# A change to a kernel

A Trainium2 kernel in Tile. Each change is traced through the code before it is run; then its result is given, and at the end why.

## The inputs

From the reference program:

~~~python
D_MODEL = 2048
BATCH = 1
SEQ = 256
DEPTH = 2
N_MIXERS = 2
N_SSM_LAYERS = (DEPTH + 1) // 2
N_ATTN_LAYERS = DEPTH // 2
SSM_EXPAND = 2
D_INNER = SSM_EXPAND * D_MODEL
SSM_HEAD_DIM = 64
SSM_HEADS = D_INNER // SSM_HEAD_DIM
SSM_GROUPS = 8
SSM_STATE = 128
CONV_WIDTH = 4
CHUNK = 128
CONV_DIM = D_INNER + 2 * SSM_GROUPS * SSM_STATE
IN_PROJ_DIM = D_INNER + CONV_DIM + SSM_HEADS
ATTN_GROUPS = ((128, 1), (512, 4), (2048, 16))
N_ATTN_GROUPS = len(ATTN_GROUPS)
HEADS_PER_GROUP = 16
ATTN_HEAD_DIM = 64
ATTN_WIDTH = HEADS_PER_GROUP * ATTN_HEAD_DIM
QKV_DIM = 3 * N_ATTN_GROUPS * ATTN_WIDTH
D_FF = 4 * D_MODEL
EPS = 1e-5
kernel_name = "hybrid_ssd_dilated_alibi_trunk"
_drawn_inputs = setup_inputs
def setup_inputs(seed: int = 0) -> dict:
    key = jax.random.key(seed)
    ks = jax.random.split(key, 20)
    f32 = jnp.float32
    nS, nA, L = N_SSM_LAYERS, N_ATTN_LAYERS, DEPTH
    def normal(k, shape, scale):
        return jax.random.normal(k, shape, f32) * scale
    x = jax.random.normal(ks[0], (BATCH, SEQ, D_MODEL), f32)
    norm_mix = 1.0 + normal(ks[1], (L, D_MODEL), 0.02)
    norm_mlp = 1.0 + normal(ks[2], (L, D_MODEL), 0.02)
    ssm_w_in = normal(ks[3], (nS, D_MODEL, IN_PROJ_DIM), D_MODEL ** -0.5)
    ssm_conv_w = normal(ks[4], (nS, CONV_WIDTH, CONV_DIM), CONV_WIDTH ** -0.5)
    ssm_conv_b = normal(ks[5], (nS, CONV_DIM), 0.02)
    dt0 = jnp.exp(jax.random.uniform(ks[6], (nS, SSM_HEADS), f32,
                                     math.log(1e-3), math.log(1e-1)))
    ssm_dt_bias = dt0 + jnp.log(-jnp.expm1(-dt0))
    ssm_a_log = jnp.log(jax.random.uniform(ks[7], (nS, SSM_HEADS), f32, 1.0, 16.0))
    ssm_d = 1.0 + normal(ks[8], (nS, SSM_HEADS), 0.02)
    ssm_norm_w = 1.0 + normal(ks[9], (nS, D_INNER), 0.02)
    ssm_w_out = normal(ks[10], (nS, D_INNER, D_MODEL), D_INNER ** -0.5)
    attn_w_qkv = normal(ks[11], (nA, D_MODEL, QKV_DIM), D_MODEL ** -0.5)
    attn_w_o = normal(ks[12], (nA, ATTN_WIDTH, D_MODEL), ATTN_WIDTH ** -0.5)
    mlp_w1 = normal(ks[13], (L, D_MODEL, D_FF), D_MODEL ** -0.5)
    mlp_w2 = normal(ks[14], (L, D_FF, D_MODEL), D_FF ** -0.5)
    final_norm = 1.0 + normal(ks[15], (D_MODEL,), 0.02)
    return {"x": x, "norm_mix": norm_mix, "norm_mlp": norm_mlp,
            "ssm_w_in": ssm_w_in, "ssm_conv_w": ssm_conv_w, "ssm_conv_b": ssm_conv_b,
            "ssm_dt_bias": ssm_dt_bias, "ssm_a_log": ssm_a_log, "ssm_d": ssm_d,
            "ssm_norm_w": ssm_norm_w, "ssm_w_out": ssm_w_out,
            "attn_w_qkv": attn_w_qkv, "attn_w_o": attn_w_o,
            "mlp_w1": mlp_w1, "mlp_w2": mlp_w2, "final_norm": final_norm}
def setup_inputs(seed=0):
    import zlib
    import numpy as np
    out = dict(_drawn_inputs(seed))
    spreads = {}
    factors = {'norm_mlp': 2.763, 'ssm_d': 5.63, 'ssm_norm_w': 3.545, 'final_norm': 2.749}
    for name, (base, spread) in spreads.items():
        noise = np.random.default_rng([zlib.crc32(name.encode()), seed]).standard_normal(out[name].shape)
        drawn = base * np.exp(spread * noise) if base else spread * noise
        out[name] = __import__('jax').numpy.asarray(drawn.astype(out[name].dtype))
    for name, factor in factors.items():
        out[name] = (out[name] * factor).astype(out[name].dtype)
    return out
~~~

## The kernel

This version passes the check below. Parts that the changes do not touch are left out, as marked.

~~~python
import math
from contextlib import ExitStack
import concourse.bass as bass
import concourse.tile as tile
from concourse import mybir
from concourse._compat import with_exitstack
F32 = mybir.dt.float32
F32R = mybir.dt.float32r
AF = mybir.ActivationFunctionType
ALU = mybir.AluOpType
AX = mybir.AxisListType
P = 128
S = 256
NH = S // P
D = 2048
KT = D // P
EPS = 1e-5
G = 8
HG = 8
HD = 64
NHEAD = G * HG
GW = HG * HD
CW = 4
NVEC = 2 * P + NHEAD + 34 + G * 6 * (CW + 1)
AG = 3
AH = 16
NHP = AH // 2
DILATION = (1, 4, 16)
WINDOW = (128, 512, 2048)
FAR = 3.0e38
DFF = 4 * D
FC = 8
LOOKAHEAD = 3
def alibi_slope(g, h):
    n = AG * AH
    return float(2.0 ** (-8.0 * (g * AH + h + 1) / n))
def unit_plan():
    plan = []
    pairs = {3: (0, 1), 5: (2, 3)}
    for g in range(G):
        plan += [("in", g, u) for u in range(6)]
        if g == 0:
            plan.append(("dt",))
        plan += [("in", g, u) for u in range(6, 10)]
        if g in pairs:
            plan += [("out", gg, j) for j in range(4) for gg in pairs[g]]
    for gs in ((4, 5), (6,), (7,)):
        plan += [("out", gg, j) for j in range(4) for gg in gs]
    plan += mlp_plan(0)
    for hp in range(NHP):
        plan += [("qk", hp, u) for u in range(6)] + [("v", hp, u) for u in range(4)]
    plan += [("o", kq, j) for kq in range(2) for j in range(4)]
    plan += mlp_plan(1)
    return plan
CHUNK_ORDER = ("U0 U1 P1 U2 P2 U3 U4 P5 D20 D21 P3 U5 U6 P6 U7 D30 P7 D31 P4").split()
WINOGRAD = {
    "P1": ("wa", 0, 0, True), "P2": ("raw", 1, 0, True), "P5": ("wa", 0, 1, False),
    "P3": ("wb", 1, 1, True), "P6": ("wa", 1, 1, False), "P7": ("wb", 0, 1, False),
    "P4": ("wa", 1, 0, False),
}
def mlp_plan(layer):
    plan = [("w1", layer, 0, u) for u in range(8)]
    for c in range(FC):
        if c + 1 < FC:
            for item in CHUNK_ORDER:
                if item[0] == "U":
                    plan.append(("w1", layer, c + 1, int(item[1])))
                elif item[0] == "P":
                    plan.append(("w2", layer, c, item))
                else:
                    plan.append(("w2", layer, c, int(item[1]), int(item[2])))
        else:
            plan += [("w2", layer, c, j, q) for j in range(4) for q in range(2)]
    return plan
@with_exitstack
def hybrid_trunk_kernel(ctx: ExitStack, tc: tile.TileContext, a: dict, out: bass.AP):
    nc = tc.nc
    const = ctx.enter_context(tc.tile_pool(name="const", bufs=1))
    wts = ctx.enter_context(tc.tile_pool(name="wts", bufs=1))
    work = ctx.enter_context(tc.tile_pool(name="work", bufs=1))
    psum = ctx.enter_context(tc.tile_pool(name="psum", bufs=1, space=bass.MemoryType.PSUM))
    dram = ctx.enter_context(tc.tile_pool(name="dram", bufs=1, space=bass.MemoryType.DRAM))
    def mm_bank(name):
        return psum.tile([P, 512], F32, tag="mm", name=name, bufs=4)
    def sm_bank(name):
        return psum.tile([P, 512], F32, tag="sm", name=name, bufs=4)
    x_res = const.tile([P, NH, D], F32, name="x_res")
    gains = const.tile([P, 4, KT], F32, name="gains")
    ident = const.tile([P, P], F32, name="ident")
    halves = const.tile([P, 32], F32, name="halfpow")
    halfpow = halves[:, :NH]
    nc.gpsimd.memset(halfpow, -0.5)
    nc.scalar.activation(halves[:, NH:2 * NH], halfpow, AF.Square)
    ssq_junk = const.tile([P, 512], F32, name="ssq_junk")
    nc.vector.memset(ssq_junk, 0.0)
    def warm(n):
        ps = sm_bank("warm")
        for _ in range(n):
            nc.tensor.matmul(ps, ssq_junk[:, :P], ssq_junk, start=True, stop=True)
    warm(2)
    plan = unit_plan()
    ready, load, high, low = {}, {}, {}, {}
    mlp_pool, sums_of = [None], {}
    cursor = [0, 0]
    latest = [None]
    def source(u):
        kind = u[0]
        if kind == "in":
            return a["w_in"][u[1] * 10 + u[2]], 2048
        if kind == "dt":
            return a["w_dt"], 2048
        if kind == "out":
            return a["w_out"][u[1] * 4 + u[2]], 2048
        if kind == "qk":
            return a["w_qk"][u[1] * 6 + u[2]], 2048
        if kind == "v":
            return a["w_v"][u[1] * 4 + u[2]], 1536
        if kind == "o":
            return a["w_o"][u[1] * 4 + u[2]], 2048
        if kind == "w1":
            return a["w1"][(u[1] * FC + u[2]) * 8 + u[3]], 2048
        if len(u) == 4:
            q, j = WINOGRAD[u[3]][1:3]
        else:
            j, q = u[3:]
        return a["w2"][((u[1] * FC + u[2]) * 4 + j) * 2 + q], 2048
    def fetch(i, ends=(16,)):
        src, n = source(plan[i])
        product = plan[i][3] if plan[i][0] == "w2" and len(plan[i]) == 4 else None
        where, _, _, begins = WINOGRAD.get(product, ("raw", 0, 0, True))
        if where == "raw":
            raw = wts.tile([P, 2048], F32, tag="raw", name=f"raw{i}", bufs=3)
        elif begins:
            raw = sums_of[where] = mlp_pool[0].tile([P, 2048], F32, tag=where, name=f"{where}{i}", bufs=1)
        else:
            raw = sums_of[where]
        wh = wts.tile([P, 2048], F32R, tag="wh", name=f"wh{i}", bufs=3)
        wl = wts.tile([P, 2048], F32R, tag="wl", name=f"wl{i}", bufs=3)
        ready[i] = (wh, wl)
        for k0, k1 in zip((0, *ends), ends):
            c = slice(k0 * n // 16, k1 * n // 16)
            if begins:
                load[i] = nc.sync.dma_start(raw[:, c], src[:, c]).ins
            else:
                nc.gpsimd.dma_start(raw[:, c], src[:, c], accum_op=ALU.add)
            with ExitStack() as order:
                if plan[i][0] in ("w1", "w2"):
                    order.enter_context(tc.issue_after(high[i - 1]))
                    order.enter_context(tc.issue_after(low[i - 1]))
                if product == "P4":
                    high[i] = nc.scalar.activation(wh[:, c], raw[:, c], AF.Copy, scale=-1.0).ins
                    low[i] = nc.vector.scalar_tensor_tensor(
                        wl[:, c], raw[:, c], -1.0, wh[:, c].bitcast(F32),
                        op0=ALU.mult, op1=ALU.subtract).ins
                else:
                    high[i] = nc.scalar.activation(wh[:, c], raw[:, c], AF.Copy).ins
                    low[i] = nc.vector.tensor_tensor(wl[:, c], raw[:, c], wh[:, c].bitcast(F32),
                                                     ALU.subtract).ins
            yield
    def take(*u):
        i = cursor[0]
        assert plan[i] == u, (plan[i], u)
        cursor[0] += 1
        while cursor[1] < min(len(plan), i + LOOKAHEAD):
            for _ in fetch(cursor[1], (8, 16) if cursor[1] < 6 else (16,)):
                pass
            cursor[1] += 1
        return ready.pop(i)
    def cols_units(us, xs, names, cuts=(), first=False, between=None):
        ws = [take(*u) for u in us]
        banks = [mm_bank(name) for name in names]
        ends = (0, *cuts, KT)
        for k0, k1 in zip(ends, ends[1:]):
            for (wh, wl), ps in zip(ws, banks):
                order = [(kt, part) for kt in range(k0, k1) for part in range(2)]
                if first and k0 == 0 and ps is banks[0]:
                    order[:4] = [(0, 1), (1, 1), (0, 0), (1, 0)]
                for kt, part in order:
                    n = S if part else 2 * S
                    latest[0] = nc.tensor.matmul(
                        ps[:, :n], (wh, wl)[part][:, kt * P:(kt + 1) * P],
                        xs[:, kt, :, :].rearrange("p a t -> p (a t)")[:, :n],
                        start=((kt, part) == order[0] and k0 == 0),
                        stop=((kt, part) == (KT - 1, 1)), skip_group_check=True).ins
                if between is not None and k0 == 0 and ps is banks[0]:
                    between()
        return banks
    def cols_many(us, xs, names, cuts=(12,)):
        banks = cols_units(us[:2], xs, names[:2], cuts, first=True)
        yield from banks
        for u, name in zip(us[2:], names[2:]):
            yield cols_units([u], xs, [name])[0]
    def cols_sum(ps, name):
        cross = work.tile([P, S], F32, tag="cross", name=name + "x", bufs=2)
        nc.scalar.activation(cross, ps[:, S:], AF.Copy)
        tot = work.tile([P, S], F32, tag="tot", name=name + "t", bufs=2)
        nc.vector.tensor_tensor(tot, ps[:, :S], cross, ALU.add)
        return tot
    def rows_unit(banks, us, lhs, k0, nk, n, first, last):
        ws = [take(*u) for u in us]
        kn = nk * len(us)
        for m in range(NH):
            t = slice(m * P, (m + 1) * P)
            for i in range(kn):
                wh, wl = ws[i // nk]
                c = slice((i % nk) * n, (i % nk + 1) * n)
                st, sp = first and i == 0, last and i == kn - 1
                hi, lo = lhs(k0 + i, 0, t), lhs(k0 + i, 1, t)
                nc.tensor.matmul(banks[m][:, :n], hi, wh[:, c], start=st, stop=False)
                nc.tensor.matmul(banks[m][:, :n], hi, wl[:, c], start=False, stop=False)
                latest[0] = nc.tensor.matmul(banks[m][:, :n], lo, wh[:, c], start=False, stop=sp).ins
    def add_residual(banks, j):
        for m in range(NH):
            xc = x_res[:, m, j * 512:(j + 1) * 512]
            nc.vector.tensor_tensor(xc, banks[m], xc, ALU.add)
    def root(dst, ssq, n, name):
        t = work.tile([P, NH], F32, tag="root", name=name, bufs=2)
        k = ssq.shape[-1]
        nc.vector.tensor_scalar(t[:, :k], ssq, 1.0 / n, EPS, ALU.mult, ALU.add)
        nc.gpsimd.tensor_tensor(dst, t[:, :k], halfpow[:, :k], ALU.pow)
    def split_x(xs, kt, src, gain):
        g = gain[:, kt:kt + 1]
        nc.scalar.activation(xs[:, kt, 0, :], src, AF.Copy, scale=g)
        nc.vector.scalar_tensor_tensor(xs[:, kt, 1, :], src, g, xs[:, kt, 0, :].bitcast(F32),
                                       op0=ALU.mult, op1=ALU.subtract)
    def squares(ssq, j):
        for m in range(NH):
            nc.scalar.activation(ssq_junk, x_res[:, m, j * 512:(j + 1) * 512], AF.Square,
                                 accum_out=ssq[:, m, j:j + 1])
    def along_rows(rs, name):
        ps = sm_bank(name + "b")
        for m in range(NH):
            nc.tensor.transpose(ps[:, m * P:(m + 1) * P], rs[:, m:m + 1].to_broadcast([P, P]), ident)
        rb = work.tile([P, S], F32, tag="rb", name=name + "rb", bufs=2)
        nc.scalar.activation(rb, ps[:, :S], AF.Copy)
        return rb
    class Normed:
        def __init__(self, i):
            self.i, self.name = i, f"xn{i}"
            self.xs = None
        def begin(self):
            self.ssq = work.tile([P, NH, 4], F32, tag="ssq", name=self.name + "q", bufs=2)
            self.xs = work.tile([P, KT, 2, S], F32R, tag="xs", name=self.name, bufs=1)
        def chunk(self, j):
            if self.xs is None:
                self.begin()
            for k2 in range(2):
                ps = sm_bank(f"{self.name}p{j}{k2}")
                for q in range(2):
                    kt = 4 * j + 2 * k2 + q
                    for m in range(NH):
                        nc.tensor.transpose(ps[:, q * S + m * P:q * S + (m + 1) * P],
                                            x_res[:, m, kt * P:(kt + 1) * P], ident)
                for q in range(2):
                    split_x(self.xs, 4 * j + 2 * k2 + q, ps[:, q * S:(q + 1) * S], gains[:, self.i])
            squares(self.ssq, j)
            if j == 3:
                self.factors()
        def factors(self, tot=None):
            name = self.name
            if tot is None:
                tot = work.tile([P, NH], F32, tag="ssqt", name=name + "s", bufs=2)
                nc.vector.tensor_reduce(tot, self.ssq, AX.X, ALU.add)
            self.rs = work.tile([P, NH], F32, tag="rs", name=name + "r", bufs=2)
            root(self.rs, tot, D, name + "rt")
            self.rb = along_rows(self.rs, name)
    def step_on(nx, j):
        if nx is not None:
            with tc.high_priority():
                nx.chunk(j)
    def ssm(nx):
        sp = ctx_ssm.enter_context(tc.tile_pool(name="ssm", bufs=1))
        n0 = Normed(0)
        n0.begin()
        xs = n0.xs
        loads = [fetch(0, (1, 4, 8, 12, 16)), fetch(1, (4, 8, 12, 16)), fetch(2, (4, 8, 12, 16))]
        cursor[1] = 3
        at = 0
        xt = []
        for j in range(4):
            n = KT if j == 0 else 0
            t = sp.tile([P, n + (8 if j else 4) * S], F32, tag="y3t", name=f"xt0_{j}", bufs=4)
# ... lines 283 to 297 left out
        vecs = sp.tile([P, -(-NVEC // 16) * 16], F32, name="vecs")[:, :NVEC]
# ... lines 299 to 304 left out
        sums = sp.tile([P, 4 * S], F32, tag="ab", name="xsq", bufs=1)
# ... lines 306 to 314 left out
        for i in range(2):
            t = sp.tile([P, S + 16], F32, name=f"upad{i}")[:, :S + 3]
            nc.gpsimd.memset(t[:, :3], 0.0)
            upad.append(t)
        sm = {}
        def steps():
            ps = cols_units([("dt",)], xs, ["dt"])[0]
            tot = cols_sum(ps, "dt")
            raw = sp.tile([P, P], F32, tag="dtraw", name="dtraw")
# ... lines 324 to 328 left out
            e = sp.tile([P, P], F32, name="dte")
            nc.vector.scalar_tensor_tensor(e, raw, -1.0, raw, op0=ALU.mult, op1=ALU.max)
            nc.scalar.activation(e, e, AF.Exp, scale=-1.0)
            den = sp.tile([P, P], F32, name="dtden")
# ... lines 333 to 336 left out
            s2 = sp.tile([P, P], F32, name="dts2")
# ... lines 338 to 352 left out
            dta = sp.tile([P, 2, NH, NHEAD], F32, name="dta")
# ... lines 354 to 358 left out
            acs = sp.tile([P, NH, NHEAD], F32, name="acs")
# ... lines 360 to 364 left out
            scratch = dram.tile([NH, NHEAD * P], F32, name="acs_rows")
# ... lines 366 to 368 left out
            dec = sp.tile([P, NHEAD], F32, name="dec")
# ... lines 370 to 372 left out
            eacs = sp.tile([P, NHEAD], F32, name="eacs")
# ... lines 374 to 376 left out
        def conv_tile(g, u, ps, tot=None):
# ... lines 378 to 383 left out
            acc = sp.tile([P, S], F32, tag="acc", name=name + "a", bufs=2)
# ... lines 385 to 388 left out
            o = sp.tile([P, S], F32, tag="conv", name=name + "o", bufs=7)
            nc.scalar.activation(o, acc, AF.Silu, bias=cw[:, 4:5])
            return o
        def split(src, n, tag, name):
            t = sp.tile([P, 2, n], F32R, tag=tag, name=name, bufs=2 if n == P else 1)
            nc.scalar.activation(t[:, 0], src, AF.Copy)
            nc.vector.tensor_tensor(t[:, 1], src, t[:, 0].bitcast(F32), ALU.subtract)
            return t
        def cross(ps, lhs, rhs):
            nc.tensor.matmul(ps, lhs[:, 0], rhs[:, 0], start=True, stop=False)
            nc.tensor.matmul(ps, lhs[:, 0], rhs[:, 1], start=False, stop=False)
            nc.tensor.matmul(ps, lhs[:, 1], rhs[:, 0], start=False, stop=True)
        def group(g, before):
# ... lines 402 to 436 left out
            for m in range(NH):
                z = sp.tile([P, GW], F32, tag="z", name=f"zs{g}_{m}", bufs=2)
                nc.scalar.activation(z, banks[m], AF.Silu, scale=n0.rs[:, m:m + 1])
                zs.append(z)
            ab = sp.tile([P, NH, HG, P], F32, tag="ab", name=f"ab{g}", bufs=1)
# ... lines 442 to 446 left out
            def bc(v):
                return v.unsqueeze(2).to_broadcast([P, HG, HD])
            def heads(t):
                return t.rearrange("p (h d) -> p h d", h=HG)
# ... lines 451 to 455 left out
            cb = sp.tile([P, NH, P], F32, tag="cb", name=f"cbm{g}", bufs=1)
# ... lines 457 to 471 left out
            for m in range(NH):
# ... lines 473 to 475 left out
                t = sp.tile([P, GW], F32, tag="xdt", name=f"xdt{g}_{m}", bufs=2)
                nc.vector.tensor_tensor(heads(t), heads(ps), bc(sm["dt"][:, m, hs]), ALU.mult)
                xdt.append(t)
                t = sp.tile([P, GW], F32, tag="xd", name=f"xd{g}_{m}", bufs=2)
                nc.vector.tensor_tensor(heads(t), heads(ps), bc(dskip[:, hs]), ALU.mult)
                xd.append(t)
                if m == 0:
                    t = sp.tile([P, GW], F32, tag="yo", name=f"xdd{g}", bufs=1)
# ... lines 484 to 494 left out
            for m in range(NH):
# ... lines 496 to 504 left out
                if m == 1:
                    ps = sm_bank(f"yo{g}")
                    cross(ps, cs, state)
                    yo = sp.tile([P, GW], F32, tag="yo", name=f"yos{g}", bufs=1)
# ... lines 509 to 511 left out
                sq = sp.tile([P, 1], F32, tag="sq", name=f"sq{g}_{m}", bufs=2)
                nc.scalar.activation(ssq_junk, y, AF.Square, accum_out=sq)
                rq = sp.tile([P, 1], F32, tag="rq", name=f"rq{g}_{m}", bufs=2)
# ... lines 515 to 518 left out
            y3t = sp.tile([P, 4, 2, S], F32R, tag="y3t", name=f"y3t{g}", bufs=4)
# ... lines 520 to 534 left out
            y3[g] = y3t
        def project(gs, nxt=None, before=None):
            for j in range(4):
                banks = [mm_bank(f"wo{gs[0]}_{j}_{m}") for m in range(NH)]
                for g in gs:
                    lhs = lambda k, part, t, g=g: y3[g][:, k, part, t]
                    rows_unit(banks, [("out", g, j)], lhs, 0, 4, 512, g == gs[0], g == gs[-1])
                add_residual(banks, j)
                step_on(nxt, j)
                if before is not None and j in (0, 3):
                    next(before, None)
        before = None
# ... lines 547 to 554 left out
        project((4, 5), before=before)
        project((6,))
        project((7,), nx)
    def attention(xn, nx):
        ap = ctx_att.enter_context(tc.tile_pool(name="att", bufs=1))
        dist = ap.tile([P, 3, AG, P], F32, name="dist")
        nc.scalar.dma_start(dist, a["dist"])
        xs, rs, rb = xn.xs, xn.rs, xn.rb
        lhs_x = lambda k, part, t: xs[:, k, part, t]
        oT = ap.tile([P, NHP, 2, S], F32R, name="oT")
        def probs(hp, hl, qb, qa, ka, kl):
            nm = f"{hp}_{hl}_{qb}"
            nk = (qb + 1) * P
            sc = ap.tile([P, AG, S], F32, tag="sc", name="sc" + nm, bufs=4)
# ... lines 569 to 578 left out
            mx = ap.tile([P, 1], F32, tag="mx", name="mx" + nm, bufs=2)
            nc.vector.tensor_reduce(mx, sc[:, :, :nk], AX.XY, ALU.max, negate=True)
            den = ap.tile([P, 1], F32, tag="den", name="den" + nm, bufs=2)
            nc.scalar.activation(sc[:, :, :nk], sc[:, :, :nk], AF.Exp, bias=mx, accum_out=den)
            rden = ap.tile([P, 1], F32, tag="rden", name="rden" + nm, bufs=2)
# ... lines 584 to 586 left out
        def pair(hp):
# ... lines 588 to 594 left out
            for u, ps in enumerate(made):
                tot = cols_sum(ps, names[u])
                t = ap.tile([P, S], F32, tag="qk", name=names[u] + "s", bufs=2)
# ... lines 598 to 600 left out
                for hl in range(2):
                    own = slice(hl * HD, (hl + 1) * HD)
                    far = slice((1 - hl) * HD, (2 - hl) * HD)
                    if u < AG:
                        both = ap.tile([P, S], F32R, tag="qa", name=f"qa{hp}_{g}_{hl}", bufs=9)
# ... lines 606 to 608 left out
                    else:
                        both = ap.tile([P, S], F32R, tag="ka", name=f"ka{hp}_{g}_{hl}", bufs=9)
                        nc.scalar.activation(both[own], t[own], AF.Copy)
                        nc.scalar.activation(both[far], both[own], AF.Copy)
                        low = ap.tile([P, S], F32R, tag="kl", name=f"kl{hp}_{g}_{hl}", bufs=9)
# ... lines 614 to 620 left out
            for m in range(NH):
                v = ap.tile([P, 384], F32, tag="v", name=f"vs{hp}_{m}", bufs=4)
# ... lines 623 to 625 left out
            for hl in range(2):
                sc = [probs(hp, hl, qb, qa, ka, kl) for qb in range(NH)]
                pT = ap.tile([P, AG, 3, P], F32, tag="pT", name=f"pT{hp}_{hl}", bufs=2)
# ... lines 629 to 640 left out
            for g in range(AG):
                for b in range(NH):
                    for hl in range(2):
                        hr = slice(hl * HD, (hl + 1) * HD)
                        nc.tensor.matmul(ps[hr, b * P:S], vs[b][:, g * P + hl * HD:g * P + (hl + 1) * HD],
                                         pTs[hl][:, g, 2 * b:2 + b, :].rearrange("p i k -> p (i k)"),
                                         start=(g == 0 and b == 0), stop=(g == AG - 1 and b == NH - 1),
                                         skip_group_check=True)
            nc.scalar.activation(oT[:, hp, 0, :], ps[:, :S], AF.Copy)
            nc.vector.tensor_tensor(oT[:, hp, 1, :], ps[:, :S], oT[:, hp, 0, :].bitcast(F32),
                                    ALU.subtract)
        for hp in range(NHP):
            pair(hp)
        lhs_o = lambda k, part, t: oT[:, k, part, t]
        for kq in range(2):
            for j in range(4):
                banks = [mm_bank(f"o{kq}_{j}_{m}") for m in range(NH)]
                rows_unit(banks, [("o", kq, j)], lhs_o, 4 * kq, 4, 512, True, True)
                add_residual(banks, j)
                if kq == 1:
                    step_on(nx, j)
    def mlp(layer, pool, xn, done):
        xs, rs, rb = xn.xs, xn.rs, xn.rb
        mlp_pool[0] = pool
        def in_order(make):
            with tc.issue_after(latest[0]):
                return make()
        def chunk(c):
            act = pool.tile([P, 8, 2, S], F32R, tag="act", name=f"act{layer}_{c}", bufs=2)
            r = pool.tile([P, 8, S], F32, tag="r", name=f"r{layer}_{c}", bufs=1)
            return act, r
        def evacuate(c, u, ps, act, r):
            name = f"h{layer}_{c}_{u}"
            tot = cols_sum(ps, name)
            t = r[:, u]
            nc.vector.scalar_tensor_tensor(t, tot, 0.0, rb, op0=ALU.max, op1=ALU.mult)
            nc.scalar.activation(t, t, AF.Square)
            nc.scalar.activation(act[:, u, 0, :], t, AF.Copy)
            nc.vector.tensor_tensor(act[:, u, 1, :], t, act[:, u, 0, :].bitcast(F32), ALU.subtract)
        def combine(c, r):
            t1, t2 = slice(0, P), slice(P, S)
            a11, a12, a21, a22 = r[:, :4, t1], r[:, 4:, t1], r[:, :4, t2], r[:, 4:, t2]
            s = [pool.tile([P, 4, P], F32, tag="s", name=f"s{layer}_{c}_{k}", bufs=2) for k in range(2)]
            parts = {}
            def split(k, t):
                parts[k] = pool.tile([P, 4, 2, P], F32R, tag=f"s{k}", name=f"sp{layer}_{c}_{k}", bufs=1)
                nc.scalar.activation(parts[k][:, :, 0], t, AF.Copy)
                nc.vector.tensor_tensor(parts[k][:, :, 1], t, parts[k][:, :, 0].bitcast(F32), ALU.subtract)
            nc.vector.tensor_tensor(s[0], a21, a22, ALU.subtract)
            split(1, s[0])
            nc.vector.scalar_tensor_tensor(s[1], s[0], -1.0, a11, op0=ALU.mult, op1=ALU.subtract)
            split(2, s[1])
            s4 = pool.tile([P, 4, P], F32, tag="s", name=f"s{layer}_{c}_3", bufs=2)
            nc.vector.scalar_tensor_tensor(s4, a12, -1.0, s[1], op0=ALU.mult, op1=ALU.subtract)
            split(4, s4)
            s3 = pool.tile([P, 4, P], F32, tag="s", name=f"s{layer}_{c}_2", bufs=2)
            nc.vector.tensor_tensor(s3, a11, a21, ALU.add)
            split(3, s3)
            return parts
        def product(c, item, ps, lhs, first):
            wh, wl = take("w2", layer, c, item)
            with tc.issue_after(latest[0]):
                for i in range(4):
                    n = slice(i * 512, (i + 1) * 512)
                    for part, w in ((0, wh), (0, wl), (1, wh)):
                        latest[0] = nc.tensor.matmul(
                            ps, lhs(i, part), w[:, n], start=(first and i == 0 and part == 0 and w is wh),
                            stop=(i == 3 and part == 1), skip_group_check=True).ins
        def put(m, j, ps, op):
            xc = x_res[:, m, j * 512:(j + 1) * 512]
            nc.vector.tensor_tensor(xc, xc, ps, op)
        act, r = chunk(0)
        us, names = [("w1", layer, 0, u) for u in range(8)], [f"h{layer}_0_{u}" for u in range(8)]
        for u, ps in enumerate(cols_many(us, xs, names)):
            evacuate(0, u, ps, act, r)
        for c in range(FC - 1):
            parts = combine(c, r)
            act_next, r_next = chunk(c + 1)
            banks = {}
            def half(k0, t):
                return lambda i, part: act[:, k0 + i, part, t]
            t1, t2 = slice(0, P), slice(P, S)
            of = {"P1": half(0, t1), "P2": half(4, t1), "P4": half(4, t2)}
            for k, item in ((1, "P5"), (2, "P6"), (3, "P7"), (4, "P3")):
                of[item] = lambda i, part, k=k: parts[k][:, i, part]
            lhs = lambda k, part, t: act[:, k, part, t]
            for item in CHUNK_ORDER:
                if item[0] == "U":
                    u = int(item[1])
                    ps = in_order(lambda: cols_units([("w1", layer, c + 1, u)], xs,
                                                     [f"h{layer}_{c + 1}_{u}"], first=(u == 0))[0])
                    evacuate(c + 1, u, ps, act_next, r_next)
                elif item[0] == "D":
                    j, q = int(item[1]), int(item[2])
                    if q == 0:
                        banks[j] = [mm_bank(f"d{layer}_{c}_{j}_{m}") for m in range(NH)]
                    in_order(lambda: rows_unit(banks[j], [("w2", layer, c, j, q)], lhs, 4 * q, 4, 512,
                                               q == 0, q == 1))
                    if q == 1:
                        add_residual(banks[j], j)
                else:
                    where = {"P1": "x", "P6": "x", "P7": "x", "P4": "x", "P5": "w", "P3": "w",
                             "P2": "z"}[item]
                    first = where not in banks
                    if first:
                        banks[where] = sm_bank(f"p{where}{layer}_{c}")
                    product(c, item, banks[where], of[item], first)
                    for m, j, op in {"P1": [(0, 0, ALU.add)], "P2": [(0, 0, ALU.add)],
                                     "P5": [(1, 1, ALU.add)], "P3": [(0, 1, ALU.subtract)],
                                     "P6": [(0, 1, ALU.subtract)], "P7": [(1, 1, ALU.add)],
                                     "P4": [(1, 0, ALU.subtract)]}[item]:
                        put(m, j, banks[where], op)
            act, r = act_next, r_next
        c = FC - 1
        lhs = lambda k, part, t: act[:, k, part, t]
        for j in range(4):
            banks = [mm_bank(f"d{layer}_{c}_{j}_{m}") for m in range(NH)]
            us = [("w2", layer, c, j, q) for q in range(2)]
            if j == 3:
                rows_unit(banks, us, lhs, 0, 4, 512, True, True)
            else:
                for q in range(2):
                    rows_unit(banks, us[q:q + 1], lhs, 4 * q, 4, 512, q == 0, q == 1)
            add_residual(banks, j)
            done(j)
    n1, n2, n3 = Normed(1), Normed(2), Normed(3)
    with ExitStack() as ctx_ssm:
        ssm(n1)
    with tc.tile_pool(name="mlp0", bufs=1) as pool:
        mlp(0, pool, n1, lambda j: step_on(n2, j))
    with ExitStack() as ctx_att:
        attention(n2, n3)
    with tc.tile_pool(name="mlp1", bufs=1) as pool:
        fin = []
        ssq = pool.tile([P, NH, 4], F32, name="fssq")
        mean = pool.tile([P, NH, 28], F32, name="fmean")[:, :, :2]
        xf = x_res
        def gained(j):
            if j == 0:
                fin.append(pool.tile([P, D], F32, tag="wb", name="fin", bufs=1))
                nc.scalar.dma_start(fin[0], a["final_norm"].to_broadcast([P, D]))
            c = slice(j * 512, (j + 1) * 512)
            for m in range(NH):
                nc.scalar.activation(ssq_junk, x_res[:, m, c], AF.Square, accum_out=ssq[:, m, j:j + 1])
                eng = nc.vector if j == 3 else nc.gpsimd
                eng.tensor_tensor(xf[:, m, c], x_res[:, m, c], fin[0][:, c], ALU.mult)
            if j == 2:
                nc.vector.tensor_reduce(mean[:, :, 0], ssq[:, :, :3], AX.X, ALU.add)
                nc.vector.tensor_scalar(mean[:, :, 0], mean[:, :, 0], 1.0 / D, EPS, ALU.mult, ALU.add)
        mlp(1, pool, n3, gained)
        assert cursor[0] == len(plan)
        for m in range(NH):
            ms = mean[:, m, 1:2]
            nc.vector.tensor_scalar(ms, ssq[:, m, 3:4], 1.0 / D, mean[:, m, 0:1], ALU.mult, ALU.add)
            rs = pool.tile([P, 1], F32, name=f"frs{m}")
            nc.gpsimd.tensor_tensor(rs, ms, halfpow[:, :1], ALU.pow)
# ... lines 797 to 803 left out
def _layout(inputs):
# ... lines 805 to 807 left out
    def cols(w):
        k, n = w.shape
        t = w.reshape(k // P, P, n // P, P).transpose(2, 1, 0, 3)
        return t.reshape(n // P, P, k)
    def rows(w, nk, n):
        k, m = w.shape
        t = w.reshape(k // (P * nk), nk, P, m // n, n).transpose(0, 3, 2, 1, 4)
        return t.reshape(k // (P * nk), m // n, P, nk * n)
# ... lines 816 to 827 left out
    order = []
# ... lines 829 to 835 left out
    w1 = np.stack([cols(f["mlp_w1"][l]) for l in range(2)])
    w2 = np.stack([rows(f["mlp_w2"][l], 4, 512).reshape(FC, 2, 4, P, 2048).transpose(0, 2, 1, 3, 4)
                   for l in range(2)])
# ... lines 839 to 851 left out
    return {
# ... lines 853 to 867 left out
        "w_o": cc(w_o.reshape(8, P, 2048)),
        "w1": cc(w1.reshape(-1, P, 2048)),
        "w2": cc(w2.reshape(-1, P, 2048)),
    }
def kernel(**inputs):
    import concourse.bacc as bacc
    from concourse.bass_utils import run_bass_kernel_spmd
    arrays = _layout(inputs)
    nc = bacc.Bacc("TRN2", target_bir_lowering=False, num_devices=1)
    aps = {k: nc.dram_tensor("in_" + k, v.shape, F32, kind="ExternalInput").ap() for k, v in arrays.items()}
    out = nc.dram_tensor("out_0", (S, D), F32, kind="ExternalOutput").ap()
    with tile.TileContext(nc, schedule_with_timeline_sim=True) as tc:
        hybrid_trunk_kernel(tc, aps, out)
    r = run_bass_kernel_spmd(nc, [{"in_" + k: v for k, v in arrays.items()}], core_ids=[0])
    return r.results[0]["out_0"].reshape(1, S, D)
~~~

## The check

Each version is built for the chip and then run in the instruction-level simulator with its race detector on. The run must end, and the outputs must be finite and agree with the reference within bounds. A version can fail by a data race, a semaphore race, a deadlock, NaN or inf, wrong values, a read of memory that it has not written, or a refusal by the build. The simulator fills memory that was never written with NaN and refuses most reads of bytes that still belong to an earlier tile. Tile gives a tile its slot at its first write; tiles of one tag take their slots in the order in which the code first writes them, while other ready work may be reordered; a deadlock over slots is found when the kernel is built. The race detector takes semaphore waits and drains, with what follows from them, as order. Queue order serves between TensorE's matmuls and transposes, except in the row-tile case below; on another engine it does not order a compute instruction's write after an earlier compute instruction's read, whatever the distance. It also counts as data races, when nothing orders them, two engines on one PSUM bank and 32-partition quadrant, reads included; two matmuls from different row tiles of one tiling mode into one bank and quadrant; and two Pool instructions in which different Q7 cores both read or both write the same 16 partitions, the cores being counted from each operand's start partition. A wait on an engine's compute instruction covers its earlier compute instructions. Most reads of SBUF or PSUM bytes last written under another tensor's name are refused, padding included.

## Change 1, to the kernel above

~~~diff
--- before.py
+++ after.py
@@ -30,7 +30,6 @@
 FAR = 3.0e38
 DFF = 4 * D
 FC = 8
-LOOKAHEAD = 3
 def alibi_slope(g, h):
     n = AG * AH
     return float(2.0 ** (-8.0 * (g * AH + h + 1) / n))
@@ -52,11 +51,10 @@
     plan += [("o", kq, j) for kq in range(2) for j in range(4)]
     plan += mlp_plan(1)
     return plan
-CHUNK_ORDER = ("U0 U1 P1 U2 P2 U3 U4 P5 D20 D21 P3 U5 U6 P6 U7 D30 P7 D31 P4").split()
-WINOGRAD = {
-    "P1": ("wa", 0, 0, True), "P2": ("raw", 1, 0, True), "P5": ("wa", 0, 1, False),
-    "P3": ("wb", 1, 1, True), "P6": ("wa", 1, 1, False), "P7": ("wb", 0, 1, False),
-    "P4": ("wa", 1, 0, False),
+CHUNK_ORDER = ("1a U0 1b U1 5a U2 5b 3a U3 3b U4 6a U5 6b 7a U6 7b 2a 4a U7 2b 4b").split()
+PRODUCTS = {
+    "1": ("A", 0, 0, "load"), "5": ("A", 0, 1, "add"), "6": ("A", 1, 1, "add"), "4": ("A", 1, 0, "sum"),
+    "3": ("B", 1, 1, "load"), "7": ("B", 0, 1, "add"), "2": ("raw", 1, 0, "load"),
 }
 def mlp_plan(layer):
     plan = [("w1", layer, 0, u) for u in range(8)]
@@ -65,10 +63,8 @@
             for item in CHUNK_ORDER:
                 if item[0] == "U":
                     plan.append(("w1", layer, c + 1, int(item[1])))
-                elif item[0] == "P":
+                else:
                     plan.append(("w2", layer, c, item))
-                else:
-                    plan.append(("w2", layer, c, int(item[1]), int(item[2])))
         else:
             plan += [("w2", layer, c, j, q) for j in range(4) for q in range(2)]
     return plan
@@ -80,10 +76,24 @@
     work = ctx.enter_context(tc.tile_pool(name="work", bufs=1))
     psum = ctx.enter_context(tc.tile_pool(name="psum", bufs=1, space=bass.MemoryType.PSUM))
     dram = ctx.enter_context(tc.tile_pool(name="dram", bufs=1, space=bass.MemoryType.DRAM))
+    class Slots:
+        def __init__(self, n):
+            self.order, self.user = list(range(n)), {}
+        def peek(self, among):
+            return next(k for k in self.order if k in among)
+        def use(self, k, i=None):
+            self.order.remove(k)
+            self.order.append(k)
+            self.user[k] = i
+            return k
+    banks_of, raws, splits = Slots(8), Slots(3), Slots(4)
+    def bank(name, among):
+        k = banks_of.use(banks_of.peek(among))
+        return psum.tile([P, 512], F32, tag=f"b{k}", name=name, bufs=1)
     def mm_bank(name):
-        return psum.tile([P, 512], F32, tag="mm", name=name, bufs=4)
+        return bank(name, range(4))
     def sm_bank(name):
-        return psum.tile([P, 512], F32, tag="sm", name=name, bufs=4)
+        return bank(name, range(4, 8))
     x_res = const.tile([P, NH, D], F32, name="x_res")
     gains = const.tile([P, 4, KT], F32, name="gains")
     ident = const.tile([P, P], F32, name="ident")
@@ -120,34 +130,49 @@
         if kind == "w1":
             return a["w1"][(u[1] * FC + u[2]) * 8 + u[3]], 2048
         if len(u) == 4:
-            q, j = WINOGRAD[u[3]][1:3]
+            q, j = PRODUCTS[u[3][0]][1:3]
+            j += 2 * (u[3][1] == "b")
         else:
             j, q = u[3:]
         return a["w2"][((u[1] * FC + u[2]) * 4 + j) * 2 + q], 2048
+    def chunked(i):
+        return plan[i][0] == "w1" and plan[i][2] > 0 or plan[i][0] == "w2" and len(plan[i]) == 4
+    def split_slot(i):
+        return splits.peek(range(4 if chunked(i) else 3))
     def fetch(i, ends=(16,)):
         src, n = source(plan[i])
-        product = plan[i][3] if plan[i][0] == "w2" and len(plan[i]) == 4 else None
-        where, _, _, begins = WINOGRAD.get(product, ("raw", 0, 0, True))
+        item = plan[i][3] if plan[i][0] == "w2" and len(plan[i]) == 4 else None
+        where, _, _, how = PRODUCTS[item[0]] if item else ("raw", 0, 0, "load")
         if where == "raw":
-            raw = wts.tile([P, 2048], F32, tag="raw", name=f"raw{i}", bufs=3)
-        elif begins:
-            raw = sums_of[where] = mlp_pool[0].tile([P, 2048], F32, tag=where, name=f"{where}{i}", bufs=1)
+            k = raws.use(raws.peek(range(2 if chunked(i) else 3)))
+            raw = wts.tile([P, 2048], F32, tag=f"raw{k}", name=f"raw{i}", bufs=1)
+        elif how == "load":
+            if where + item[1] == "Aa":
+                pool, tag = wts, f"raw{raws.use(2)}"
+            else:
+                pool, tag = mlp_pool[0], where + item[1]
+            raw = pool.tile([P, 2048], F32, tag=tag, name=f"{where}{item[1]}{i}", bufs=1)
         else:
-            raw = sums_of[where]
-        wh = wts.tile([P, 2048], F32R, tag="wh", name=f"wh{i}", bufs=3)
-        wl = wts.tile([P, 2048], F32R, tag="wl", name=f"wl{i}", bufs=3)
+            raw = sums_of[where + item[1]]
+        if item:
+            sums_of[where + item[1]] = raw
+        k = splits.use(split_slot(i), i)
+        pool = wts if k < 3 else mlp_pool[0]
+        wh = pool.tile([P, 2048], F32R, tag=f"wh{k}", name=f"wh{i}", bufs=1)
+        wl = pool.tile([P, 2048], F32R, tag=f"wl{k}", name=f"wl{i}", bufs=1)
         ready[i] = (wh, wl)
         for k0, k1 in zip((0, *ends), ends):
             c = slice(k0 * n // 16, k1 * n // 16)
-            if begins:
+            if how == "load":
                 load[i] = nc.sync.dma_start(raw[:, c], src[:, c]).ins
-            else:
+            elif how == "add":
                 nc.gpsimd.dma_start(raw[:, c], src[:, c], accum_op=ALU.add)
             with ExitStack() as order:
                 if plan[i][0] in ("w1", "w2"):
                     order.enter_context(tc.issue_after(high[i - 1]))
                     order.enter_context(tc.issue_after(low[i - 1]))
-                if product == "P4":
+                if how == "sum":
+                    nc.vector.tensor_tensor(raw[:, c], raw[:, c], sums_of["raw" + item[1]][:, c], ALU.add)
                     high[i] = nc.scalar.activation(wh[:, c], raw[:, c], AF.Copy, scale=-1.0).ins
                     low[i] = nc.vector.scalar_tensor_tensor(
                         wl[:, c], raw[:, c], -1.0, wh[:, c].bitcast(F32),
@@ -161,14 +186,14 @@
         i = cursor[0]
         assert plan[i] == u, (plan[i], u)
         cursor[0] += 1
-        while cursor[1] < min(len(plan), i + LOOKAHEAD):
+        while cursor[1] < len(plan) and splits.user.get(split_slot(cursor[1]), -1) < i:
             for _ in fetch(cursor[1], (8, 16) if cursor[1] < 6 else (16,)):
                 pass
             cursor[1] += 1
         return ready.pop(i)
-    def cols_units(us, xs, names, cuts=(), first=False, between=None):
+    def cols_units(us, xs, names, cuts=(), first=False, between=None, made=None):
         ws = [take(*u) for u in us]
-        banks = [mm_bank(name) for name in names]
+        banks = made or [mm_bank(name) for name in names]
         ends = (0, *cuts, KT)
         for k0, k1 in zip(ends, ends[1:]):
             for (wh, wl), ps in zip(ws, banks):
@@ -662,41 +687,57 @@
     def mlp(layer, pool, xn, done):
         xs, rs, rb = xn.xs, xn.rs, xn.rb
         mlp_pool[0] = pool
+        left, right = slice(0, P), slice(P, S)
         def in_order(make):
             with tc.issue_after(latest[0]):
                 return make()
-        def chunk(c):
-            act = pool.tile([P, 8, 2, S], F32R, tag="act", name=f"act{layer}_{c}", bufs=2)
-            r = pool.tile([P, 8, S], F32, tag="r", name=f"r{layer}_{c}", bufs=1)
-            return act, r
-        def evacuate(c, u, ps, act, r):
-            name = f"h{layer}_{c}_{u}"
-            tot = cols_sum(ps, name)
-            t = r[:, u]
-            nc.vector.scalar_tensor_tensor(t, tot, 0.0, rb, op0=ALU.max, op1=ALU.mult)
-            nc.scalar.activation(t, t, AF.Square)
-            nc.scalar.activation(act[:, u, 0, :], t, AF.Copy)
-            nc.vector.tensor_tensor(act[:, u, 1, :], t, act[:, u, 0, :].bitcast(F32), ALU.subtract)
-        def combine(c, r):
-            t1, t2 = slice(0, P), slice(P, S)
-            a11, a12, a21, a22 = r[:, :4, t1], r[:, 4:, t1], r[:, :4, t2], r[:, 4:, t2]
-            s = [pool.tile([P, 4, P], F32, tag="s", name=f"s{layer}_{c}_{k}", bufs=2) for k in range(2)]
-            parts = {}
-            def split(k, t):
-                parts[k] = pool.tile([P, 4, 2, P], F32R, tag=f"s{k}", name=f"sp{layer}_{c}_{k}", bufs=1)
-                nc.scalar.activation(parts[k][:, :, 0], t, AF.Copy)
-                nc.vector.tensor_tensor(parts[k][:, :, 1], t, parts[k][:, :, 0].bitcast(F32), ALU.subtract)
-            nc.vector.tensor_tensor(s[0], a21, a22, ALU.subtract)
-            split(1, s[0])
-            nc.vector.scalar_tensor_tensor(s[1], s[0], -1.0, a11, op0=ALU.mult, op1=ALU.subtract)
-            split(2, s[1])
-            s4 = pool.tile([P, 4, P], F32, tag="s", name=f"s{layer}_{c}_3", bufs=2)
-            nc.vector.scalar_tensor_tensor(s4, a12, -1.0, s[1], op0=ALU.mult, op1=ALU.subtract)
-            split(4, s4)
-            s3 = pool.tile([P, 4, P], F32, tag="s", name=f"s{layer}_{c}_2", bufs=2)
-            nc.vector.tensor_tensor(s3, a11, a21, ALU.add)
-            split(3, s3)
-            return parts
+        class Chunk:
+            def __init__(self, c):
+                name = f"{layer}_{c}"
+                self.c = c
+                self.a1 = [pool.tile([P, 4, 2, P], F32R, tag="a1", name="a1" + name, bufs=2)]
+                if c == FC - 1:
+                    self.a1.append(pool.tile([P, 4, 2, P], F32R, tag="Bb", name="a1r" + name, bufs=1))
+                self.a2 = pool.tile([P, 4, 2, S], F32R, tag="a2", name="a2" + name, bufs=2)
+                self.r = pool.tile([P, 8, S], F32, tag="r", name="r" + name, bufs=1)
+            def evacuate(self, u, ps):
+                tot = cols_sum(ps, f"h{layer}_{self.c}_{u}")
+                t = self.r[:, u]
+                nc.vector.scalar_tensor_tensor(t, tot, 0.0, rb, op0=ALU.max, op1=ALU.mult)
+                nc.scalar.activation(t, t, AF.Square)
+                if u < 4:
+                    parts = [(a[:, u], t[:, m * P:(m + 1) * P]) for m, a in enumerate(self.a1)]
+                else:
+                    parts = [(self.a2[:, u - 4], t)]
+                for a, src in parts:
+                    nc.scalar.activation(a[:, 0], src, AF.Copy)
+                    nc.vector.tensor_tensor(a[:, 1], src, a[:, 0].bitcast(F32), ALU.subtract)
+            def plain(self, k, part, t):
+                if k < 4:
+                    return self.a1[t.start // P][:, k, part]
+                return self.a2[:, k - 4, part, t]
+            def combine(self):
+                r, c = self.r, self.c
+                a11, a12, a21, a22 = r[:, :4, left], r[:, 4:, left], r[:, :4, right], r[:, 4:, right]
+                even = ssq_junk.rearrange("p (k t) -> p k t", k=4)
+                odd = pool.tile([P, 4, P], F32, tag="s", name=f"s{layer}_{c}", bufs=1)
+                of = {"1": lambda i, part: self.a1[0][:, i, part],
+                      "2": lambda i, part: self.a2[:, i, part, left],
+                      "4": lambda i, part: self.a2[:, i, part, right]}
+                def split(item, t):
+                    sp = pool.tile([P, 4, 2, P], F32R, tag="s" + item, name=f"sp{layer}_{c}_{item}", bufs=1)
+                    nc.scalar.activation(sp[:, :, 0], t, AF.Copy)
+                    nc.vector.tensor_tensor(sp[:, :, 1], t, sp[:, :, 0].bitcast(F32), ALU.subtract)
+                    of[item] = lambda i, part: sp[:, i, part]
+                nc.vector.tensor_tensor(even, a21, a22, ALU.subtract)
+                split("5", even)
+                nc.vector.scalar_tensor_tensor(odd, even, -1.0, a11, op0=ALU.mult, op1=ALU.subtract)
+                split("6", odd)
+                nc.vector.scalar_tensor_tensor(even, a12, -1.0, odd, op0=ALU.mult, op1=ALU.subtract)
+                split("3", even)
+                nc.vector.tensor_tensor(odd, a11, a21, ALU.add)
+                split("7", odd)
+                return of
         def product(c, item, ps, lhs, first):
             wh, wl = take("w2", layer, c, item)
             with tc.issue_after(latest[0]):
@@ -706,53 +747,38 @@
                         latest[0] = nc.tensor.matmul(
                             ps, lhs(i, part), w[:, n], start=(first and i == 0 and part == 0 and w is wh),
                             stop=(i == 3 and part == 1), skip_group_check=True).ins
-        def put(m, j, ps, op):
-            xc = x_res[:, m, j * 512:(j + 1) * 512]
-            nc.vector.tensor_tensor(xc, xc, ps, op)
-        act, r = chunk(0)
+        cur = Chunk(0)
         us, names = [("w1", layer, 0, u) for u in range(8)], [f"h{layer}_0_{u}" for u in range(8)]
         for u, ps in enumerate(cols_many(us, xs, names)):
-            evacuate(0, u, ps, act, r)
+            cur.evacuate(u, ps)
+        banks = {}
+        put = {"1": ("x", 0, 0, ALU.add), "6": ("x", 0, 1, ALU.subtract), "7": ("x", 1, 1, ALU.add),
+               "4": ("x", 1, 0, ALU.subtract), "5": ("w", 1, 1, ALU.add), "3": ("w", 0, 1, ALU.subtract),
+               "2": ("z", 0, 0, ALU.add)}
+        place = {"wa": 2, "wb": 3, "xa": 4, "xb": 5, "za": 6, "zb": 7}
         for c in range(FC - 1):
-            parts = combine(c, r)
-            act_next, r_next = chunk(c + 1)
-            banks = {}
-            def half(k0, t):
-                return lambda i, part: act[:, k0 + i, part, t]
-            t1, t2 = slice(0, P), slice(P, S)
-            of = {"P1": half(0, t1), "P2": half(4, t1), "P4": half(4, t2)}
-            for k, item in ((1, "P5"), (2, "P6"), (3, "P7"), (4, "P3")):
-                of[item] = lambda i, part, k=k: parts[k][:, i, part]
-            lhs = lambda k, part, t: act[:, k, part, t]
+            of = cur.combine()
+            nxt = Chunk(c + 1)
             for item in CHUNK_ORDER:
                 if item[0] == "U":
-                    u = int(item[1])
-                    ps = in_order(lambda: cols_units([("w1", layer, c + 1, u)], xs,
-                                                     [f"h{layer}_{c + 1}_{u}"], first=(u == 0))[0])
-                    evacuate(c + 1, u, ps, act_next, r_next)
-                elif item[0] == "D":
-                    j, q = int(item[1]), int(item[2])
-                    if q == 0:
-                        banks[j] = [mm_bank(f"d{layer}_{c}_{j}_{m}") for m in range(NH)]
-                    in_order(lambda: rows_unit(banks[j], [("w2", layer, c, j, q)], lhs, 4 * q, 4, 512,
-                                               q == 0, q == 1))
-                    if q == 1:
-                        add_residual(banks[j], j)
-                else:
-                    where = {"P1": "x", "P6": "x", "P7": "x", "P4": "x", "P5": "w", "P3": "w",
-                             "P2": "z"}[item]
-                    first = where not in banks
-                    if first:
-                        banks[where] = sm_bank(f"p{where}{layer}_{c}")
-                    product(c, item, banks[where], of[item], first)
-                    for m, j, op in {"P1": [(0, 0, ALU.add)], "P2": [(0, 0, ALU.add)],
-                                     "P5": [(1, 1, ALU.add)], "P3": [(0, 1, ALU.subtract)],
-                                     "P6": [(0, 1, ALU.subtract)], "P7": [(1, 1, ALU.add)],
-                                     "P4": [(1, 0, ALU.subtract)]}[item]:
-                        put(m, j, banks[where], op)
-            act, r = act_next, r_next
+                    u, name = int(item[1]), f"h{layer}_{c + 1}_{item[1]}"
+                    ps = in_order(lambda: cols_units([("w1", layer, c + 1, u)], xs, [name],
+                                                     made=[bank(name, range(2))])[0])
+                    nxt.evacuate(u, ps)
+                    continue
+                key, m, j, op = put[item[0]]
+                key += item[1]
+                first = item[0] in "15" or item[0] == "2" and c == 0
+                if first:
+                    banks[key] = bank(f"p{key}{layer}_{c}", [place[key]])
+                product(c, item, banks[key], of[item[0]], first)
+                if item[0] != "2" or c == FC - 2:
+                    j += 2 * (item[1] == "b")
+                    xc = x_res[:, m, j * 512:(j + 1) * 512]
+                    nc.vector.tensor_tensor(xc, xc, banks[key], op)
+            cur = nxt
         c = FC - 1
-        lhs = lambda k, part, t: act[:, k, part, t]
+        lhs = cur.plain
         for j in range(4):
             banks = [mm_bank(f"d{layer}_{c}_{j}_{m}") for m in range(NH)]
             us = [("w2", layer, c, j, q) for q in range(2)]
@@ -777,7 +803,7 @@
         xf = x_res
         def gained(j):
             if j == 0:
-                fin.append(pool.tile([P, D], F32, tag="wb", name="fin", bufs=1))
+                fin.append(pool.tile([P, D], F32, tag="Ba", name="fin", bufs=1))
                 nc.scalar.dma_start(fin[0], a["final_norm"].to_broadcast([P, D]))
             c = slice(j * 512, (j + 1) * 512)
             for m in range(NH):
@@ -873,7 +899,7 @@
     import concourse.bacc as bacc
     from concourse.bass_utils import run_bass_kernel_spmd
     arrays = _layout(inputs)
-    nc = bacc.Bacc("TRN2", target_bir_lowering=False, num_devices=1)
+    nc = bacc.Bacc("TRN2", target_bir_lowering=False, num_devices=1, dynamic_dma_scratch_size=4096)
     aps = {k: nc.dram_tensor("in_" + k, v.shape, F32, kind="ExternalInput").ap() for k, v in arrays.items()}
     out = nc.dram_tensor("out_0", (S, D), F32, kind="ExternalOutput").ap()
     with tile.TileContext(nc, schedule_with_timeline_sim=True) as tc:
~~~

### Trace

1. The hunks, in order.
   - `LOOKAHEAD` is removed.
   - `CHUNK_ORDER` and `WINOGRAD` become a new order and `PRODUCTS`, with column halves a and b. `mlp_plan` emits only w1 items and 4-tuple w2 items for chunks 0 to 6.
   - `Slots` picks tags explicitly: PSUM tags b0 to b7, raw0 to raw2, wh0/wl0 to wh3/wl3, each with bufs=1.
   - `source` and `fetch` take halves, a "sum" mode, and pool tags Ab, Ba, Bb, wh3 and wl3. "Aa" lives in raw2.
   - `take` looks ahead by slot user. `cols_units` accepts `made`.
   - `mlp` gets class `Chunk` with a1 (bufs=2), a2 (bufs=2), r, s, s3/s5/s6/s7, and an extra a1 tile under tag "Bb" for the last chunk. Product 2 stays in banks 6 and 7 over chunks.
   - `fin` moves to tag "Ba". `dynamic_dma_scratch_size=4096` is set.

2. Algebra. Does the seven-product scheme still give the product? With W(q,j), A is W00, then W00+W01, then plus W11, and in "sum" plus W10, negated. B is W11, then plus W01. Operands are 5: a21-a22; 6: a22-a21-a11; 3: a11+a21-a12-a22; 7: a11+a21.
   - C01 = -(P1+P6)-(P5+P3). The W00 terms cancel, W01 keeps a11 and W11 keeps a12.
   - C11 = (P1+P6+P7)+P5 = a21·W01+a22·W11.
   - C10 = -(P1+P6+P7+P4) = a21·W00+a22·W10.
   - The order 1, 5, 3, 6, 7, 2, 4 holds per half, and `j += 2 * (item[1] == "b")` matches `source`. The values are right.

3. Product 2. `first` is true only at c == 0, and the bank is added at c == FC-2. Could another start clear banks 6 or 7 between? The U items use `range(2)`, w uses 2 and 3, x uses 4 and 5. `sm_bank` is not called by the printed mlp code until `done(j)` in the last chunk.

4. "Sum" read. `sums_of["raw" + item[1]]` must be item 2 of the same half. The plan has 2a,4a and 2b,4b adjacent, so no raw0/raw1 tile is allocated between. Aa stays in raw2 because chunked raw items use `range(2)`. Both operands of the added `tensor_tensor` are written SBUF, legal on VectorE, and the DMA accumulates into raw precede it under tracked dependencies. Closed.

5. Look-ahead. In a chunk the slot that item `cursor` would use has user cursor-4, and the loop runs while that is < i. After `take(i)` items up to i+3 are therefore fetched. Slot 3 is oldest when the first chunked item comes, and `mlp_pool[0]` is set by then, since eight unchunked w1 items stand before "1a". Non-chunked items before the first chunked one keep the old distance of three: at i=0 slot 0 has user 0, and 0 < 0 is false.

6. Space, in bytes per partition.
   - const: 16384+256+512+128+2048 = 19328.
   - wts: 9×8192 = 73728.
   - work: cross, tot and rb 6144, small tags 256, xs 32768 = 39168.
   - mlp pool: Ab, Ba, Bb 24576; wh3, wl3 16384; a1 8192; a2 16384; r 8192; s 2048; four splits 16384 = 92160.
   - mlp1 extras: 32+224+64 = 320.
   - The total is 224704. The SBUF page gives 229376 active on trn2, and less 4096 of scratch that leaves about 225,100. The margin is about 400 bytes on printed lines; lines 797 to 803 are left out. No overflow is shown.

7. PSUM tags with bufs=1. A tile now needs the fourth-previous user of its class released, instead of any free slot. In mlp each U bank is evacuated before the second next U. The w banks are allocated at 5a/5b, and their earlier tiles were last read at 3a/3b of the chunk before. No cycle shows there. How `group` holds banks over its yields is left out.

8. `Chunk` tiles. The a1 tag has bufs=2: chunk c's tile is read by products 1a and 1b, and chunk c+1 writes from U0. Two live tiles suffice. For a2, product 4b of chunk c is the last read and chunk c+2 writes from its U4, so two suffice. For r, `cur.combine()` reads r before `Chunk(c + 1)` writes its own at U0, so one slot is enough. `even` reuses `ssq_junk` under its own name, and its readers are tracked.

9. Tag "Bb", bufs=1. `Chunk` does `self.a1.append(pool.tile([P, 4, 2, P], F32R, tag="Bb", name="a1r" + name, bufs=1))` when c == FC-1. `fetch` of "3b" also takes tag "Bb". Chunk(7) is made by `nxt = Chunk(c + 1)` at c=6, before that chunk's order runs. Do the two users overlap in the wrong order? By plan position p in chunk 6: 1a p, U0 p+1, 1b p+2, U1 p+3, 5a p+4, U2 p+5, 5b p+6, 3a p+7, U3 p+8, 3b p+9.
   - c=0: Chunk(1) has no Bb tile. 3b loads it, 7b adds into it, and it is free after 7b's split.
   - c=5: the same. The slot is free after 7b.
   - c=6: `take` of U0 at p+1 fetches up to p+4 (5a). `nxt.evacuate(0, ps)` follows and writes a1r[:, 0] through `for m, a in enumerate(self.a1)`. That is a1r's first write, and it takes the Bb slot. `fetch` of 3b (p+9) comes only at `take` of p+6, later in code.

10. When is a1r released? Its last readers are the matmuls of `rows_unit` in the closing `for j in range(4)`, through `return self.a1[t.start // P][:, k, part]` with m=1, up to j=3. The raw tile of 3b in chunk 6 therefore waits for the readers of chunk 7's down projection.

11. Could those readers run without 3b? The split of 3b into wh/wl reads the waiting raw tile. Every later w1/w2 split of the layer is queued behind it by `order.enter_context(tc.issue_after(high[i - 1]))` and the `low` line. The chunk-7 weights are later items, so their wh and wl are never written. U4 to U7 of chunk 7 also need later weights, so a2 is not complete either. The reader needs 3b's split and 3b's load needs the reader: a closed cycle.

12. Does reordering escape it? Tiles of one tag are first written in code order, so 3b's tile cannot go before a1r. The other order would need 3b fetched before U0's evacuation, and step 5 allows only p+4. The cycle already exists in layer 0.

13. Remaining places. `fin` under "Ba" is called at `gained(0)`, after chunk 6's last B use, and its readers end in the same loop. The accumulating DMAs are issued from GpSimd, as the DMA page requires, and each depends on the earlier load of its tile.

14. Weighing. The algebra, the banks, the "sum" read and the printed space close. The Bb cycle is certain on every schedule and is met while slots are assigned at build, before any simulation. The thin space margin is only a possibility. The forecast is a deadlock over slots, found when the kernel is built.

Verdict before the run: it deadlocks (chance of passing: 4 in 100).

### Result

The version deadlocked.

~~~text
DeadlockException: Deadlock detected!
Tile raw275_10853 (needed by I-10856, InstDMACopy from kernel.py::167) is waiting for a slot of tag 'raw2' of pool 'wts' (bufs=1); all of that tag's slots are held by Aa253_10187.
Tile raw268_10667 (needed by I-10670, InstDMACopy from kernel.py::167) is waiting for a slot of tag 'raw1' of pool 'wts' (bufs=1); all of that tag's slots are held by raw263_10516.
Tile Bb262_10497 (needed by I-10500, InstDMACopy from kernel.py::167) is waiting for a slot of tag 'Bb' of pool 'mlp0' (bufs=1); all of that tag's slots are held by a1r0_7_10288.
Tile raw270_10731 (needed by I-10734, InstDMACopy from kernel.py::167) is waiting for a slot of tag 'raw0' of pool 'wts' (bufs=1); all of that tag's slots are held by raw265_10583.
If the tiles on a line above must be live at the same time, raise bufs= for their tag or give some of them another tag.
  line 905, in kernel: with tile.TileContext(nc, schedule_with_timeline_sim=True) as tc:
~~~

## Trying a fix

Steps 9 to 12 found it: Bb262, item 3b of chunk 6, waits for 'Bb' held by a1r0_7, while raw268, raw270 and raw275 queue behind. The repair can first-write a1r after 3b and 7b; r of chunk 7 still holds its source after the loop.

~~~diff
--- before.py
+++ after.py
@@ -697,6 +697,4 @@
                 self.c = c
                 self.a1 = [pool.tile([P, 4, 2, P], F32R, tag="a1", name="a1" + name, bufs=2)]
-                if c == FC - 1:
-                    self.a1.append(pool.tile([P, 4, 2, P], F32R, tag="Bb", name="a1r" + name, bufs=1))
                 self.a2 = pool.tile([P, 4, 2, S], F32R, tag="a2", name="a2" + name, bufs=2)
                 self.r = pool.tile([P, 8, S], F32, tag="r", name="r" + name, bufs=1)
@@ -779,4 +777,8 @@
             cur = nxt
         c = FC - 1
+        a1r, src = pool.tile([P, 4, 2, P], F32R, tag="Bb", name=f"a1r{layer}_{c}", bufs=1), cur.r[:, :4, right]
+        nc.scalar.activation(a1r[:, :, 0], src, AF.Copy)
+        nc.vector.tensor_tensor(a1r[:, :, 1], src, a1r[:, :, 0].bitcast(F32), ALU.subtract)
+        cur.a1.append(a1r)
         lhs = cur.plain
         for j in range(4):
~~~

The first write of a1r now follows 3b's load and 7b's split in code, and neither needs chunk 7's down projection, so the Bb cycle is gone. No slot is added: the 4096-byte tile fits the 8192-byte slot, and r has no later writer in the layer. The thin margin of about 400 bytes and the fixed PSUM banks in attention and in the left-out lines could still hide a second fault; a pass is more likely than not. Chance of passing: 70 in 100.

The patched version passed the check.

The run confirms that the late first write of `a1r` breaks the "Bb" cycle and that the version passes the check, though it was not run on a chip. The patch cures the fault. It keeps the tags and products of the change, and gives up only the unit-by-unit splitting of `a1r` during chunk 6's order. The second fault that the forecast feared, in space or the PSUM banks, did not show.

## Why change 1 failed

The order comes from the text of the check: tiles of one tag get their slot in the order of their first writes in code; and each slot is held until the last use of its tile. With one slot, a tile first written earlier must not depend on one first written later.

Before the change no such pair existed. `chunk` gave "act" two slots of its own, with both column halves of every unit in it. "wa" and "wb" held weights in the loop over chunks, and "wb" went to `fin` only from `gained(0)` on.

On a chip. The build stops while the instructions are being ordered, so no program exists and nothing reaches a chip.

The trace in hindsight. The forecast was right. Step 9 decided it, by placing U0's evacuation before the fetch of 3b; steps 10 and 11 closed the cycle.

Step 7 has a false statement: the w banks' "earlier tiles were last read at 3a/3b of the chunk before". At c=0 no chunk precedes; the earlier tiles in b2 and b3 come from `cols_many` through `mm_bank` and are read by `cols_sum`. Its "fourth-previous user" also fits only tiles drawn from four banks: in the chunks a U bank comes from `range(2)` and waits for the second-previous user, and a `place` bank waits for the previous one. The bank argument still holds.

Step 6 recounts to 224704 and a margin of about 400 bytes, though it rests on left-out lines and on a guess that the scratch setting is bytes per partition. The patched version keeps the same tags and sizes, so its pass settles space for the check, and also the values, product 2's banks and what `group` does, which step 7 left open.

To carry over. When a tile shares a single-slot tag with other tiles, prefetched ones above all, find its first write and last reader, and check whether a tile of that tag first written later in the code must be served before that reader can run. Count ordering edges such as `issue_after` as part of the chain.
